# A change to a kernel

A Trainium2 kernel in raw Bass. Each change is traced through the code before it is run; then its result is given, and at the end why.

## The inputs

From the reference program:

~~~python
D_MODEL = 1024
BATCH = 1
SEQ = 256
DEPTH = 1
PLE_DIM = 256
SGU_CHUNK = 128
SGU_GROUPS = 8
SGU_WIDTH = D_MODEL
SGU_GROUP_DIM = SGU_WIDTH // SGU_GROUPS
ATT_HEADS = 16
HEAD_DIM = 64
ATT_WIDTH = ATT_HEADS * HEAD_DIM
MOBA_BLOCK = 256
MOBA_TOPK = 3
Q_CHUNK = 64
REL_BUCKETS = 32
REL_MAX_DIST = 1024
D_FF = 4 * D_MODEL
EPS = 1e-6
SPLITS = (SGU_WIDTH, SGU_WIDTH, ATT_WIDTH, ATT_WIDTH, ATT_WIDTH, D_MODEL, D_MODEL)
IN_COLS = sum(SPLITS)
_gather_blocks = jax.vmap(jax.vmap(lambda blocks, idx: blocks[idx]))
SSD_HEAD_DIM = 64
D_SSD = D_MODEL
SSD_HEADS = D_SSD // SSD_HEAD_DIM
SSD_GROUPS = 2
SSD_STATE = 128
CONV_K = 4
SSD_CHUNK = 128
CONV_CH = D_SSD + 2 * SSD_GROUPS * SSD_STATE
ATTN_HEAD_DIM = 64
D_ATTN = D_MODEL
ATTN_Q_HEADS = D_ATTN // ATTN_HEAD_DIM
ATTN_KV_HEADS = 2
Q_PER_KV = ATTN_Q_HEADS // ATTN_KV_HEADS
D_KV = ATTN_KV_HEADS * ATTN_HEAD_DIM
WINDOW = 128
ATTN_SCALE = ATTN_HEAD_DIM ** -0.5
D_MIX = D_SSD + D_ATTN
MOE_GROUPS = 8
TOP_K = 2
def setup_inputs(seed=0):
    out = dict(first_inputs(seed))
    for name, value in second_inputs(seed + 1).items():
        if name != "x":
            out[name + "_2"] = value
    return out
def setup_inputs(seed=0):
    import zlib
    import numpy as np
    out = dict(_drawn_inputs(seed))
    spreads = {}
    factors = {'ln_v_g': 3.988,
     'ln_v_b': 6.666,
     'norm_ple_g': 5.083,
     'conv_b_2': 2.727,
     'd_skip_2': 6.491,
     'ssd_norm_2': 3.778,
     'attn_sinks_2': 5.111,
     'attn_norm_2': 2.793,
     'norm_ffn_2': 4.178,
     'norm_final_2': 2.818}
    for name, (base, spread) in spreads.items():
        noise = np.random.default_rng([zlib.crc32(name.encode()), seed]).standard_normal(out[name].shape)
        drawn = base * np.exp(spread * noise) if base else spread * noise
        out[name] = __import__('jax').numpy.asarray(drawn.astype(out[name].dtype))
    for name, factor in factors.items():
        out[name] = (out[name] * factor).astype(out[name].dtype)
    return out
~~~

## The kernel

This version passes the check below. Parts that the changes do not touch are left out, as marked.

~~~python
from contextlib import ExitStack
import math
import numpy as np
import concourse.bass as bass
from concourse import mybir
F32 = mybir.dt.float32
F32R = mybir.dt.float32r
I32 = mybir.dt.int32
ALU = mybir.AluOpType
ACT = mybir.ActivationFunctionType
AX_X = mybir.AxisListType.X
P = 128
D = 1024
S = 256
MT = S // P
KT = D // P
HEADS, DH = 16, 64
GROUPS = 8
BUCKETS = 32
D_FF = 4096
FT = D_FF // P
LINE = 512
# ... lines 23 to 30 left out
EARLY = 26
# ... lines 32 to 47 left out
ROWS = {}
# ... lines 49 to 60 left out
def program(nc, x_in, p_in, norm_mix_g, w_in, w_sgu, b_sgu, ln_v_g, ln_v_b, rel_bias, w_out, norm_ffn_g,
            w_ff1, w_ff2, norm_ple_g, w_ple_gate, w_ple_proj, norm_final_g, norm_mix_2, w_in_2, conv_w,
            conv_b, dt_bias, a_log, d_skip, ssd_norm, attn_sinks, attn_norm, w_out_2, norm_ffn_2,
            w_router_group, w_router_expert, w_gate, w_up, w_down, norm_final, bucket_of_line, out):
    line_dram = nc.dram_tensor("bias_line", (HEADS, LINE), F32).ap()
# ... lines 66 to 82 left out
    with ExitStack() as ctx:
        def sb(name, shape, dt=F32):
            return ctx.enter_context(nc.sbuf_tensor(name, shape, dt))
        def sem(name):
            return ctx.enter_context(nc.semaphore(name))
        def in_turn(*phases):
            made = []
            for n, phase in enumerate(phases):
                with ExitStack() as place:
                    owner = ctx if n == len(phases) - 1 else place
                    made += [owner.enter_context(nc.sbuf_tensor(*one_of)) for one_of in phase]
            return made
        raw, w_split, h_lo, slots = in_turn(
            [("raw", [P, RAW, HALF], F32), ("w_split", [P, 2, 2, 2 * HALF], F32R), ("h_lo", [P, KT, S], F32R)],
            [("slots", [P, 6, 4096], F32)])
        h_hi, heT, pick_r, pick_g, put, gates_seen, hT = in_turn(
            [("h_hi", [P, KT, S], F32R)],
            [("heT", [P, 4, P], F32), ("pick", [P, MT, 4, SLOTS], F32R), ("pick_g", [P, MT, 4, SLOTS], F32),
             ("put", [P, MT, P], F32R), ("gates_seen", [P, S], F32)],
            [("hT", [P, KT, S], F32)])
        hid_hi, hid_lo, _, merged_lo, t_hi, t_lo, xeT, _, h_e, y_lo, y_hi, areas = in_turn(
            [("hid_hi", [P, FT, S], F32R), ("hid_lo", [P, FT, S], F32R)],
            [("below_merged", [P, 9, 2048], F32), ("merged_lo", [P, KT, S], F32R)],
# ... lines 106 to 114 stand in the diff
        above = sb("above", [P, P])
        ones = sb("ones", [P, P])
        one = sb("one", [P, 2])
        ffn_scale, mix_scale, neg_mix = sb("ffn_scale", [P, MT]), sb("mix_scale", [P, MT]), sb("neg_mix", [P, MT])
        att_scale = sb("att_scale", [P, MT])
        window = sb("window", [P, S])
        table = sb("table", [BUCKETS + 1, HEADS])
        stats = sb("stats", [P, 16])
        peak = sb("peak", [P, 4, 2])
        head_sum = sb("head_sum", [P, 4, 4])
        sink_e = sb("sink_e", [P, 4, 2])
        heads4 = sb("heads4", [P, 4, HEADS])
        neg_sink = sb("neg_sink", [P, HEADS])
        dtw_hi, dtw_lo = sb("dtw_hi", [P, KT, HEADS], F32R), sb("dtw_lo", [P, KT, HEADS], F32R)
        dts_all = sb("dts_all", [P, 16 * MT * HEADS])
        dtw = dts_all[:, 0:KT * HEADS].rearrange("p (k h) -> p k h", k=KT)
        iota = sb("iota", [P, SLOTS])
        count_i = sb("count_i", [P, NE + 1], I32)
        iota_i = count_i[:, 0:SLOTS]
        def area(n, k=1):
            return areas[:, n:n + k, :].rearrange("p a n -> p (a n)")
        def rows_area(n):
            return area(n).rearrange("p (m c) -> p m c", m=MT)
        def cols_area(n, tiles=KT):
            return area(n, tiles * S // 2048).rearrange("p (k t) -> p k t", k=tiles)
# ... lines 140 to 143 left out
        b_row = area(5)[:, 1024:2048].rearrange("p (g t) -> p g t", g=GROUPS)
        softT_flat = softT[:, :, :].rearrange("p b n -> p (b n)")
        bias = area(7, 2).rearrange("p (h j) -> p h j", h=HEADS)
        w_s = area(7)[:, 0:1024].rearrange("p (g s) -> p g s", g=GROUPS)
        w_sT = area(7)[:, 1024:2048].rearrange("p (g s) -> p g s", g=GROUPS)
        small_rows, final_rows = area(5)[0:NROWS, 0:P], area(5)[0:KT, P:2 * P]
        ln_vecs = rows_area(4)
        hid = area(9)
        final_g = area(8)[:, 0:D]
        xg = rows_area(7)
        p_rows = area(8)[:, 1024:1536].rearrange("p (m c) -> p m c", m=MT)
# ... lines 155 to 157 left out
        q2T, xraw, xc, sz = (cols_area(0), area(1, 2)[:, 0:CT * (S + TAPS - 1)].rearrange("p (c t) -> p c t", c=CT),
                             area(3, 2)[:, 0:CT * S].rearrange("p (c t) -> p c t", c=CT), rows_area(5))
        scale_row = area(6)[:, 0:S]
        xtok, xdt, y, att = rows_area(6), rows_area(7), rows_area(8), rows_area(9)
        k2T = area(4)[:, 1024:1536].rearrange("p (g t) -> p g t", g=2)
        v2 = area(4)[:, 1536:1792].rearrange("p (m c) -> p m c", m=MT)
        b_tok = area(4)[:, 1792:2048].rearrange("p (g n) -> p g n", g=2)
        dt_cols = area(3)[0:HEADS, 0:S]
# ... lines 166 to 172 stand in the diff
        routerw = area(4)[:, 512:512 + KT * (EG + NE)].rearrange("p (k n) -> p k n", k=KT)
        pick = pick_r[:, :, :, :].bitcast(F32)
        gate_of_slot = stats[:, 12:13]
        logits = area(3)[:, 0:144].rearrange("p (m e) -> p m e", m=MT)
        one_hot = area(3)[:, 1100:1100 + 768].rearrange("p (n m e) -> p n m e", n=6, m=MT)
        marks, above_b, ones_b = (area(3)[:, 1100 + 128 * n:1100 + 128 * n + 64].bitcast(mybir.dt.bfloat16) for n in range(3))
        marks = marks.rearrange("p (m e) -> p m e", m=MT)
        def routing(at, *dims):
# ... lines 181 to 183 left out
            return area(3)[:, at:at + n].rearrange(spec, m=MT, **dict(zip(letters, dims)))
        tops, below, firsts, chosen = routing(144, 9), routing(162, 9, EG), routing(306, 9), routing(324, 9, EG)
        rest, tops2, below2, firsts2, chosen2 = (routing(468, 9, EG), routing(612, 9), routing(630, 9, EG), routing(774, 9),
                                                 routing(792, 9, EG))
        steps, from_top, step_exp, group_exp = routing(936, EG), routing(952, EG), routing(968, EG), routing(984, EG)
        gate_sum, gate_one, gate_two = routing(1000, 1), routing(1002, 1), routing(1004, EG)
        banks = [ctx.enter_context(nc.psum_tensor(f"bank{b}", [P, 512], F32)) for b in range(8)]
        x_loaded, p_loaded, rows_loaded, ws_loaded = sem("x_loaded"), sem("p_loaded"), sem("rows_loaded"), sem("ws_loaded")
        ln_loaded, table_loaded, bucket_loaded, heads_loaded = (sem("ln_loaded"), sem("table_loaded"),
                                                                sem("bucket_loaded"), sem("heads_loaded"))
        dtw_loaded, router_loaded, line_stored, bias_loaded = (sem("dtw_loaded"), sem("router_loaded"),
                                                               sem("line_stored"), sem("bias_loaded"))
        gains_loaded, out_stored = sem("gains_loaded"), sem("out_stored")
        landed = [sem(f"half_landed{s}") for s in range(RAW)]
        w_rounded, w_ready = sem("w_rounded"), sem("w_ready")
        panel_done, emptied_a, emptied_d = sem("panel_done"), sem("emptied_by_scalar"), sem("emptied_by_vector")
        consts_made, ws_masked = sem("consts_made"), sem("ws_masked")
# ... lines 201 to 204 left out
        squares, mean_ready, root_ready, rstd_ready = sem("squares"), sem("mean_ready"), sem("root_ready"), sem("rstd_ready")
        xn_a, xn_d, turned, hT_a, hT_d = sem("xn_by_scalar"), sem("xn_by_vector"), sem("turned"), sem("hT_by_scalar"), sem("hT_by_vector")
# ... lines 207 to 222 left out
        diag_made, diag_taken, xde_ready, state_made, state_ready, off_made = (sem("diag_made"), sem("diag_taken"), sem("xde_ready"),
                                                                               sem("state_made"), sem("state_ready"), sem("off_made"))
        y_gated = sem("y_gated")
        t_made, t_rounded, t_ready, routed, route_max, route_exp, marks_ready, ranks_made, marks_done = (
            sem("t_made"), sem("t_rounded"), sem("t_ready"), sem("routed"), sem("route_max"), sem("route_exp"), sem("marks_ready"), sem("ranks_made"), sem("marks_done"))
        pair_landed = {(w, half): sem(f"{w}_{half}_landed") for w in ("gate", "odd_gate", "up", "down")
                       for half in range(2)}
        picked, gathered, xe_a, xe_d = sem("picked"), sem("gathered"), sem("xe_by_scalar"), sem("xe_by_vector")
        gated, upped, silu_ready, he_ready = sem("gated"), sem("upped"), sem("silu_ready"), sem("he_ready")
        he_turned, heT_ready, put_turned, put_ready = sem("he_turned"), sem("heT_ready"), sem("put_turned"), sem("put_ready")
        gate_kept, flags_made = sem("gate_kept"), sem("flags_made")
        inverse_ready = sem("inverse_ready")
        z_ready = sem("z_ready")
        b_turned, b_ready, off_taken, att_added = (sem("b_turned"), sem("b_ready"), sem("off_taken"), sem("att_added"))
# ... lines 237 to 265 left out
        def parts(p):
            k, n = shape(p)
            n += P if PANELS[p][0] == "kv2" else 0
            return [w_split[:, 1 - p % 2, i, 0:k * n].rearrange("p (k n) -> p k n", k=k) for i in range(2)]
        def expert_panel(w, e, odd):
# ... lines 271 to 276 stand in the diff
        def turns_before(t):
            return 4 * (t - (t > T_MERGED))
        BESIDE_2 = (("xbc", 1), ("xbc", 2), ("z", 0), ("z", 1))
        FIRST, SECOND = pair_of(AT["z", 0]), pair_of(AT["z", 1])
        X_MLP, X_PLE, X_OUT1, X_MIX2, X_MOE = 4, 8, 10, 14, 18
# ... lines 282 to 298 left out
        def load_rows(eng, names):
            for name in names:
                first, n = ROWS[name]
                src = row_sources[name]
                to = final_rows if name == "norm_final_g" else small_rows[first:first + n]
                if name == "norm_final_g":
                    src = norm_final_g.rearrange("(c p) -> c p", p=P)
                elif name == "conv_w":
# ... lines 307 to 316 left out
        def _(sp):
            sp.dma_start(x[:, :, :], x_in[0].rearrange("(m p) c -> p m c", p=P)).then_inc(x_loaded, 16)
            for q in range(2 * NP):
                p, (kind, j) = q // 2, PANELS[q // 2]
                k = shape(p)[0] // 2
                if q >= RAW:
                    sp.wait_ge(w_ready, q - RAW + 1)
                sp.dma_start(loaded(q),
                             panel_source(kind, j)[:, k * (q % 2):k * (q % 2) + k, :]).then_inc(landed[q % RAW], 16)
                if q == 0:
                    load_rows(sp, ("norm_mix_2", "conv_w", "conv_b", "ssd_norm", "attn_norm", "norm_ffn_2"))
                if q == 1:
                    sp.dma_start(table[0:BUCKETS, :], rel_bias).then_inc(table_loaded, 16)
                    sp.dma_start(area(6)[0:BUCKETS + 1, 0:LINE], bucket_of_line).then_inc(bucket_loaded, 16)
                    sp.dma_start(w_s, w_sgu[0].rearrange("g t s -> t g s")).then_inc(ws_loaded, 16)
                if q == 3:
                    sp.dma_start(ln_vecs[:, 0, :], ln_v_g.to_broadcast([P, D])).then_inc(ln_loaded, 16)
                    sp.dma_start(ln_vecs[:, 1, :], ln_v_b.to_broadcast([P, D])).then_inc(ln_loaded, 16)
                    sp.dma_start(b_row.rearrange("p g t -> p (g t)"),
                                 b_sgu.rearrange("a g t -> a (g t)").to_broadcast([P, D])).then_inc(ln_loaded, 16)
                if q == 11:
# ... lines 338 to 348 stand in the diff
                    for e in range(2):
                        if isinstance(i, int) and (w, i) == ("gate", 0):
                            sp.wait_ge(turned, turns_before(T_SSD) + 4)
                        elif isinstance(i, int) and (w, i, e) == ("up", 0, 0):
                            sp.wait_ge(w_ready, 2 * NP)
                        elif isinstance(i, int) and (w, i, e) in (("up", 0, 1), ("down", 0, 0)):
                            sp.wait_ge(panel_done, NP - 1)
                        elif isinstance(i, int) and (w, i) in (("down", 0), ("gate", 1)):
                            sp.wait_ge(panel_done, NP)
                        cond = {} if beyond is None else {"cond": tokens[e] > beyond}
                        sp.dma_start(expert_panel(w, e, odd)[:, part, :],
                                     weights[0, 2 * pair + e].rearrange("(p k) n -> p k n", p=P)[:, part, :],
                                     **cond).then_inc(pair_landed["odd_gate" if w == "gate" and odd else w, half], 16)
            def tokens_of(pair, e):
                return sp.value_load(count_i[0:1, bass.ds(2 * pair + e, 1)], min_val=0, max_val=S)
# ... lines 364 to 370 stand in the diff
                for i in (EARLY + 1, EARLY + 2):
                    next_load("up", i)
                    next_load("gate", i + 1)
                    next_load("down", i)
                next_load("up", EARLY + 3)
                next_load("down", EARLY + 3)
                for i in range(EARLY + 4, PAIRS - 1):
                    next_load("gate", i)
                    next_load("up", i)
                    next_load("down", i)
                for w in ("gate", "up", "down"):
                    next_load(w, PAIRS - 1)
# ... lines 383 to 388 stand in the diff
            with sp.If(fullest > SLOTS):
                with sp.Fori(1, PASSES) as r:
                    for w in ("gate", "up", "down"):
                        load(w, r * PAIRS, 0, 0, r * SLOTS)
                    load("gate", r * PAIRS + 1, 1, 1, r * SLOTS)
                    rest_of_pass(r * PAIRS, r * SLOTS)
            for n in range(2 * MT):
                m, part = n // 2, slice(512 * (n % 2), 512 * (n % 2) + 512)
                sp.wait_ge(out_ready, n + 1)
                sp.dma_start(out[0, P * m:P * m + P, part], xn[:, m, part]).then_inc(out_stored, 16)
            sp.wait_ge(out_stored, 32 * MT)
        @block.gpsimd
        def _(pool):
            link = linker(pool, pool_step)
            for made in (ident[:, :], window[:, :]):
# ... lines 404 to 406 left out
            nc.gpsimd.affine_select(out=ident[:, :], in_=ident[:, :], compare_op=ALU.not_equal, fill=1.0, base=0,
# ... lines 408 to 422 left out
            pool.dma_start(line_dram, soft[0:HEADS, :, :].rearrange("p a b -> p (a b)")[:, 0:LINE]).then_inc(line_stored, 16)
            pool.wait_ge(line_stored, 16)
            pool.wait_ge(sgu_mixed, 4)
            pool.dma_start(bias, bass.AP(line_dram.tensor, 0, [[1, P], [LINE, HEADS], [1, S]])).then_inc(bias_loaded, 16)
# ... lines 427 to 436 left out
            pool.wait_ge(turned, turns_before(T_MIX2) + 4)
# ... lines 438 to 454 left out
            for half in range(2):
                pool.wait_ge(x_ready, X_OUT1 + 2 * half + 2)
                for m in range(MT):
# ... lines 458 to 460 left out
                    nc.gpsimd.tensor_tensor(to, row, gain, ALU.mult).then_inc(t_made, 1)
# ... lines 462 to 465 left out
        def _(act):
            link = linker(act, act_step)
            act_ = nc.scalar.activation
            def sum_squares(src, n, squared, first=0):
                for i in range(D // n):
                    part = slice(n * i, n * i + n)
                    last = act_(squared[:, 0, part], src[:, 0, part], ACT.Square,
                                accum_out=stats[:, first + i:first + i + 1])
                last.then_inc(squares, 1)
# ... lines 475 to 487 left out
            def turn(t, places=range(4)):
                _, gain = TURNS[t]
                for b in places:
                    act.wait_ge(turned, turns_before(t) + b + 1)
                    for k in (2 * b, 2 * b + 1):
                        psum = turn_bank(t, b)[:, S * (k % 2):S * (k % 2) + S]
                        last = act_((hT if t == T_FFN2 else h_hi)[:, k, :], psum, ACT.Copy, scale=col(gain, k) if gain else 1.0)
                    last.then_inc(hT_a, 1)
            def split(*halves):
                for q in halves:
# ... lines 498 to 566 left out
            def round_merged(n, first, last_one, groups):
                act.wait_ge(merged, n)
                act_(merged_hi[:, first:last_one, :], sgbT[:, first:last_one, :], ACT.Copy, scale=0.5).then_inc(hT_a, groups)
            def head_turned(n):
# ... lines 571 to 573 left out
                act_(softT[:, n % 2, :], banks[6 + n % 2][:, 0:384], ACT.Copy).then_inc(softT_ready, 1)
# ... lines 575 to 680 left out
            act.wait_ge(heads_loaded, 64)
# ... lines 682 to 740 left out
            act_(rows_area(0)[:, 0, :], att[:, 0, :], ACT.Square, accum_out=stats[:, 0:1]).then_inc(squares, 1)
# ... lines 742 to 759 left out
            last.then_inc(squares, 1)
# ... lines 761 to 777 left out
            last.then_inc(squares, 1)
            norm(T_FFN2, MT)
            act.wait_ge(rstd_ready, norms[0])
            for m in range(MT):
                act.wait_ge(t_made, 3 + m)
# ... lines 783 to 787 left out
            def gather(couple, half, bank=0):
                act.wait_ge(gathered, 4 * couple + 2 * half + 1)
                act_(xeT[:, 4 * half:4 * half + 2].rearrange("p k o s -> p (k o s)"), banks[bank][:, :], ACT.Copy).then_inc(xe_a, 1)
            def experts(couple, odd, first=False, last=False):
                i = 2 * couple + odd
                closing = odd and last
                act.wait_ge(gated, 2 * i + 2)
                act_(h_e[:, :], banks[2][:, :], ACT.Silu).then_inc(silu_ready, 1)
                if odd and not last:
                    gather(couple + 1, 0)
                act.wait_ge(he_turned, i + 1)
                act_(heT[:, :, :].rearrange("p c s -> p (c s)"), banks[2][:, :], ACT.Copy).then_inc(heT_ready, 1)
                act.wait_ge(put_turned, i + 1)
                if not first:
                    act.wait_ge(ye_d, i)
                act_(gates_seen[:, :], banks[3][:, 0:S], ACT.Copy, accum_out=gate_of_slot).then_inc(gate_kept, 1)
                if odd and not last:
                    gather(couple + 1, 1)
                act.wait_ge(gate_kept, i + 1)
                for half in range(2):
                    if closing and half == 0:
                        act.wait_ge(half_downed, couple + 1)
                    else:
                        act.wait_ge(downed, 2 * i + 2)
                    act_(y_hi[:, 512 * half:512 * half + 512], banks[half][:, :], ACT.Copy, scale=gate_of_slot).then_inc(ye_a, 1)
# ... lines 813 to 838 left out
            act_(xn[:, 0, 512:], banks[5][:, :], ACT.Square, accum_out=stats[:, 2:3]).then_inc(squares, 1)
            norm(None, MT)
        @block.tensor
        def _(pe):
            mm, turn_tile = nc.tensor.matmul, nc.tensor.transpose
# ... lines 844 to 847 left out
            def turn(t, places=range(4)):
                src, _ = TURNS[t]
                for b in places:
                    for k in (2 * b, 2 * b + 1):
                        for m in range(MT):
                            at = S * (k % 2) + P * m
                            last = turn_tile(turn_bank(t, b)[:, at:at + P], src[:, m, P * k:P * k + P], ident[:, :])
                    last.then_inc(turned, 1)
            def hT_ready(t, k=KT - 1):
                pe.wait_ge(hT_d, 4 * t + k // 2 + 1)
            def product(psum, a, a_at, b, b_at, start, stop, shared=False):
                for n, (i, j) in enumerate(((0, 0), (0, 1), (1, 0))):
                    last = mm(psum, a[i][a_at], b[j][b_at], start=(start and n == 0), stop=(stop and n == 2),
# ... lines 861 to 906 left out
            def score_pair(j):
# ... lines 908 to 910 left out
                for e in range(2):
                    mm(banks[4 + e][:, P:384], qT[rows[e], j, P:S], kT[rows[e], j, :], start=True, stop=True)
                for e in range(2):
                    mm(banks[4 + e][:, 0:P], qT[rows[e], j, 0:P], kT[rows[e], j, 0:P], start=True, stop=True).then_inc(scored, 1)
            def turn_pair(j):
                if j:
                    pe.wait_ge(heads_kept, 2 * j)
                for e in range(2):
                    pe.wait_ge(inverse_ready, 2 * j + e + 1)
                    for c in range(3):
                        n = 3 * e + c
                        last = turn_tile(banks[6 + n // 4][:, P * (n % 4):P * (n % 4) + P], soft[:, e, P * c:P * c + P], ident[:, :])
                        if n in (3, 5):
                            last.then_inc(probs_turned, 1)
            def values_pair(j):
                pe.wait_ge(softT_ready, 2 * j + 2)
                for m, tokens in ((0, slice(0, S)), (1, slice(P, S))):
                    for e in range(2):
                        last = mm(banks[7][DH * e:DH * e + DH, S + tokens.start:2 * S], va[:, m, DH * (2 * j + e):DH * (2 * j + e) + DH],
# ... lines 930 to 932 left out
            def turn_probs(n):
# ... lines 934 to 936 left out
                for c in range(3):
                    last = turn_tile(banks[6 + n % 2][:, P * c:P * c + P], soft[:, n % 2, P * c:P * c + P], ident[:, :])
                last.then_inc(probs_turned, 1)
            def values(n, v, c0):
                pe.wait_ge(softT_ready, n + 1)
                bank, b = banks[6 + n % 2], n % 2
                mm(bank[:, 384:448], softT[:, b, 256:384], v[:, 0, c0:c0 + DH], start=True, stop=True)
                mm(bank[:, 448:512], softT[:, b, 0:128], v[:, 0, c0:c0 + DH], start=True, stop=False)
                mm(bank[:, 448:512], softT[:, b, 128:256], v[:, 1, c0:c0 + DH], start=False, stop=True).then_inc(heads_out, 1)
# ... lines 946 to 949 left out
            pe.wait_ge(rows_loaded, 16 * len(ROWS))
            turn_tile(banks[4][:, 0:NROWS], small_rows, ident[0:NROWS, 0:NROWS])
            turn_tile(banks[4][:, NROWS:NROWS + KT], final_rows, ident[0:KT, 0:KT]).then_inc(rows_turned, 1)
            turn(T_MIX, (1, 2))
            pe.wait_ge(cols_ready, 1)
            turn(T_MIX, (3,))
            whole("v", 0, T_MIX)
            pe.wait_ge(table_loaded, 16)
            pe.wait_ge(bucket_loaded, 16)
            pe.wait_ge(table_ones, 1)
            mm(banks[5][0:HEADS, 0:LINE], table[:, :], area(6)[0:BUCKETS + 1, 0:LINE], start=True, stop=True)\
                .then_inc(line_ready, 1)
            pe.wait_ge(ws_masked, 1)
            for g in range(GROUPS):
                last = turn_tile(banks[6 + g // 4][:, P * (g % 4):P * (g % 4) + P], w_s[:, g, :], ident[:, :])
            last.then_inc(ws_turned, 1)
# ... lines 966 to 971 left out
            for i in range(4):
                for g in (2 * i, 2 * i + 1):
                    for m in range(MT):
                        at = S * (g % 2) + P * m
                        last = mm(banks[4 + i][:, at:at + P], v_rows[:, m, P * g:P * g + P], w_sT[:, g, :], start=True, stop=True)
# ... lines 977 to 1010 left out
            for j in range(8):
                p = AT["ff2", j]
                if j == 3:
                    pe.wait_ge(p_loaded, 16)
                    for k in range(2):
                        for m in range(MT):
                            last = turn_tile(banks[0][:, S * k + P * m:S * k + P * m + P], p_rows[:, m, P * k:P * k + P], ident[:, :])
# ... lines 1018 to 1068 left out
            for m in range(MT):
                last = mm(banks[5][:, P * m:P * m + P], mix_scale[:, m:m + 1].to_broadcast([P, P]), ident[:, :], start=True, stop=True)
# ... lines 1071 to 1073 left out
            for m in range(MT):
                last = turn_tile(banks[4][:, S + HEADS * m:S + HEADS * m + HEADS], dt_cols[:, P * m:P * m + P],
                                 ident[0:HEADS, 0:HEADS])
# ... lines 1077 to 1095 left out
            mm(banks[7][:, 32:48], ones[:, :], a[:, 0, :], start=True, stop=True).then_inc(sums_made, 1)
            banks_empty(p)
            def score_pair_2(j):
# ... lines 1099 to 1102 left out
                for e in range(2):
                    mm(banks[4 + e][:, S:384], q2T[rows[e], j, 0:P], k2T[rows[e], j // 4, 0:P], start=True, stop=True)\
# ... lines 1105 to 1121 left out
            def project_out(j, first, last_one, quarters=range(4), fresh=None):
                p = AT["wo2", j]
                for k in (k for c in quarters for k in (2 * c, 2 * c + 1)):
# ... lines 1125 to 1128 left out
                    for m in range(MT):
                        ins = product(banks[4 + 2 * m + j % 2][:, :], h, (every, k, slice(P * m, P * m + P)),
                                      parts(p), (every, k, every), first and k == 0, last_one and k == KT - 1)
# ... lines 1132 to 1135 left out
            for m in range(MT):
                for g in range(SSD_G):
                    last = mm(banks[5][:, 256 * m + P * g:256 * m + P * g + P], xc[:, 8 + g, P * m:P * m + P],
# ... lines 1139 to 1143 left out
            for b in range(4):
# ... lines 1145 to 1148 left out
                for c in range(4):
                    last = turn_tile(x_turn_bank(b)[:, P * c:P * c + P], xc[:, 4 * half + c, P * m:P * m + P], ident[:, :])
# ... lines 1151 to 1156 left out
            for g in range(SSD_G):
                last = turn_tile(banks[5][:, P * g:P * g + P], xc[:, 8 + g, 0:P], ident[:, :])
            last.then_inc(b_turned, 1)
            def diagonal(m):
# ... lines 1161 to 1163 left out
                for n in range(HEADS):
                    if n % 4 == 0:
                        pe.wait_ge(decay_ready, 4 * m + n // 4 + 1)
                    last = mm(banks[SECOND + n // 8][:, DH * (n % 8):DH * (n % 8) + DH], decay[:, n, :],
                              xdt[:, m, DH * n:DH * n + DH], start=True, stop=True)
                last.then_inc(diag_made, 1)
            def segments(*places):
                for n in places:
# ... lines 1172 to 1174 left out
                    for i in range(4):
                        last = mm(banks[FIRST + n % 2][:, P * i:P * i + P], a[:, m, 4 * q + i:4 * q + i + 1].to_broadcast([P, P]),
# ... lines 1177 to 1189 left out
            for g in range(SSD_G):
                last = mm(banks[FIRST + g][:, :], b_tok[:, g, :], xde[:, 512 * g:512 * g + 512], start=True, stop=True)
# ... lines 1192 to 1196 left out
            for g in range(SSD_G):
                last = mm(banks[SECOND + g][:, :], xc[:, 10 + g, P:S], state[:, 512 * g:512 * g + 512], start=True, stop=True)
# ... lines 1199 to 1211 left out
            turn(T_FFN2, (0, 1))
            project_out(1, True, True, (2, 3))
            pe.wait_ge(router_loaded, 32)
            def route(half):
                pe.wait_ge(hT_d, 4 * T_FFN2 + half + 1)
                pe.wait_ge(hT_a, 4 * T_FFN2 + half + 1)
                for m in range(MT):
                    for k in range(4 * half, 4 * half + 4):
                        last = mm(banks[m][:, 0:72], hT[:, k, P * m:P * m + P], routerw[:, k, :], start=(k == 0), stop=(k == KT - 1))
                return last
            route(0)
            pe.wait_ge(x_ready, X_MIX2)
# ... lines 1224 to 1230 stand in the diff
            mm(ranks[:, 0:NE], above_b, marks[:, 0, :], start=True, stop=True)
            mm(ranks[:, NE:2 * NE], ones_b, marks[:, 0, :], start=True, stop=False)
            mm(ranks[:, NE:2 * NE], above_b, marks[:, 1, :], start=False, stop=True)
            mm(ranks[:, 2 * NE:3 * NE], ones_b, marks[:, 0, :], start=True, stop=False)
            mm(ranks[:, 2 * NE:3 * NE], ones_b, marks[:, 1, :], start=False, stop=True).then_inc(ranks_made, 1)
            def gather(couple, half, first_bank=0):
                for b in range(2):
                    for k in range(4 * half + 2 * b, 4 * half + 2 * b + 2):
                        for m in range(MT):
                            for t in (t_hi, t_lo):
                                last = mm(banks[first_bank + b][:, S * (k % 2):S * (k % 2) + S], t[:, m, P * k:P * k + P],
# ... lines 1242 to 1245 left out
            def scatter_half(half, m, closing=False):
                for y in (y_hi, y_lo):
                    last = mm(banks[4 + 2 * m + half][:, :], put[:, m, :], y[:, 512 * half:512 * half + 512],
# ... lines 1249 to 1255 left out
            def last_scatter(final):
# ... lines 1257 to 1260 left out
                    last = scatter_half(0, m, True)
                last.then_inc(half_scattered, 1)
                pe.wait_ge(ye_a, 4 * final + 4)
                pe.wait_ge(ye_d, 2 * final + 2)
# ... lines 1265 to 1271 stand in the diff
                for w, bank, done in (("gate", banks[2], gated), ("up", banks[3], upped)):
                    if w == "up" and not first_one:
                        pe.wait_ge(put_ready, i)
                    for k in range(KT):
                        if k % 4 == 0 and w == "gate":
                            pe.wait_ge(pair_landed["odd_gate" if odd else w, k // 4], 32 * (couple + 1))
                        elif k % 4 == 0:
# ... lines 1279 to 1285 stand in the diff
                    pe.wait_ge(ye_a, 2 * i)
                    pe.wait_ge(ye_d, i)
                if odd and not last_one:
                    pe.wait_ge(picked, couple + 2)
                    gather(couple + 1, 0)
                if not odd and not first_one:
                    scatter()
                pe.wait_ge(he_ready, i + 1)
                for c in range(4):
                    last = turn_tile(banks[2][:, P * c:P * c + P], h_e[:, :].rearrange("s (p c) -> s c p", c=4)[:, c, :], ident[:, :])
                last.then_inc(he_turned, 1)
                pe.wait_ge(picked_g, couple + 1)
                for m in range(MT):
                    last = turn_tile(banks[3][:, P * m:P * m + P], pick_g[:, m, 2 * odd:2 * odd + 2, :].rearrange("p e s -> p (e s)"),
                                     ident[:, :])
                last.then_inc(put_turned, 1)
                if odd and not last_one:
                    pe.wait_ge(xe_a, 2 * couple + 3)
                    pe.wait_ge(xe_d, 2 * couple + 3)
                    gather(couple + 1, 1)
                if odd:
                    scatter()
                pe.wait_ge(heT_ready, i + 1)
                if odd and not last_one:
                    pe.wait_ge(xe_a, 2 * couple + 4)
                    pe.wait_ge(xe_d, 2 * couple + 4)
                pe.wait_ge(pair_landed["down", 0], 32 * (i + 1))
                def down(c, half):
                    for e in range(2):
                        last = mm(banks[half][SLOTS * e:SLOTS * e + SLOTS, :], heT[:, c, SLOTS * e:SLOTS * e + SLOTS],
                                  expert_panel("down", e, odd)[:, c, 512 * half:512 * half + 512],
                                  start=(c == 0), stop=(c == 3))
                    return last
                for half in range(2):
                    down(0, half)
                down(1, 0)
                down(1, 1).then_inc(downed, 1)
                pe.wait_ge(pair_landed["down", 1], 32 * (i + 1))
                if odd and last_one:
                    for half in range(2):
                        down(2, half)
                        if half == 0:
                            down(3, 0).then_inc(half_downed, PAIRS // 2)
                        else:
                            down(3, 1).then_inc(downed, 1)
                else:
                    for half in range(2):
                        down(2, half)
                    down(3, 0)
                    down(3, 1).then_inc(downed, 1)
            def start_pass(first):
                pe.wait_ge(picked, first + 1)
                gather(first, 0)
# ... lines 1339 to 1345 stand in the diff
                    experts(first + j, 1)
                final = first + (PAIRS // 2 - 1)
                experts(final, 0)
                experts(final, 1, last_one=True)
                last_scatter(final)
# ... lines 1351 to 1357 left out
            with pe.If(fullest > SLOTS):
                with pe.Fori(1, PASSES) as r:
# ... lines 1360 to 1362 left out
        def _(dve):
# ... lines 1364 to 1367 left out
            def sum_squares(src, n, squared, first=1):
                for i in range(D // n):
                    part = slice(n * i, n * i + n)
                    last = nc.vector.tensor_tensor_reduce(squared[:, 1, part], src[:, 1, part], src[:, 1, part], 1.0, 0.0,
                                                          ALU.mult, ALU.add, stats[:, first + i:first + i + 1])
                link(last)
            def rstd(n_stats, width, in_halves=False):
                norms[0] += 1
                dve.wait_ge(squares, norms[0])
# ... lines 1377 to 1382 left out
            def turn(t, places=range(4)):
                _, gain = TURNS[t]
                for b in places:
                    if t == T_FFN2:
                        dve.wait_ge(turned, turns_before(t) + b + 1)
                    else:
                        dve.wait_ge(hT_a, 4 * t + b + 1)
                    for k in (2 * b, 2 * b + 1):
                        psum = turn_bank(t, b)[:, S * (k % 2):S * (k % 2) + S]
                        if t == T_FFN2:
                            last = ts(hT[:, k, :], psum, col(gain, k), None, ALU.mult)
                        elif gain:
# ... lines 1395 to 1398 left out
            def split(*halves):
                for q in halves:
# ... lines 1401 to 1418 left out
            def empty(kind, j):
                p = AT[kind, j]
                dve.wait_ge(panel_done, p + 1)
                for b, engine in enumerate(EMPTIED_BY[kind]):
# ... lines 1423 to 1429 left out
                    elif kind == "va":
                        ins = copy(va[:, b, half], bank[:, :])
                    elif kind == "wo":
                        ins = tt(x[:, b, half], bank[:, :], x[:, b, half], ALU.add)
                    elif kind == "kv2":
                        ins = tt(k2T, bank[:, :].rearrange("p (g t) -> p g t", g=2),
                                 scale_row.unsqueeze(1).to_broadcast([P, 2, S]), ALU.mult)
                    elif kind == "xbc":
# ... lines 1438 to 1441 left out
            def head_scores(n):
# ... lines 1443 to 1449 left out
                if n >= HEADS:
                    for part, m, to in ((slice(0, S), 1, 0), (slice(S, 384), 0, 1)):
                        last = nc.vector.tensor_tensor_reduce(soft[:, b, part], bank[:, part], mask if m else own, neg_mix[:, m:m + 1],
# ... lines 1453 to 1455 left out
                tt(soft[:, b, late], bank[:, late], mask, ALU.add)
                tt(soft[:, b, early], bank[:, early], own, ALU.add).then_inc(scores_taken, 1)
                dve.wait_ge(scores_taken, n + 1)
                nc.vector.tensor_reduce(peak[:, n % 4, 0:1], soft[:, b, late], AX_X, ALU.max, negate=True)
                nc.vector.tensor_reduce(peak[:, n % 4, 1:2], soft[:, b, early], AX_X, ALU.max, negate=True).then_inc(peak_ready, 1)
            def head_norm(n):
# ... lines 1462 to 1464 left out
                ts(soft[:, b, late], soft[:, b, late], head_sum[:, n % 4, 2:3], None, ALU.mult)
                ts(soft[:, b, early], soft[:, b, early], head_sum[:, n % 4, 3:4], None, ALU.mult).then_inc(inverse_ready, 1)
# ... lines 1467 to 1476 left out
            def merge(first, last_one):
                dve.wait_ge(heads_kept, 2 * last_one)
                tiles = slice(first, last_one)
                tt(sgbT[:, tiles, :], sgbT[:, tiles, :], uT[:, tiles, :], ALU.add).then_inc(merged, 1)
            def split_merged(first, last_one, groups):
                dve.wait_ge(hT_a, 4 * T_MERGED + last_one // 2)
# ... lines 1483 to 1489 left out
            nc.vector.memset(table[BUCKETS:BUCKETS + 1, :], 1.0).then_inc(table_ones, 1)
# ... lines 1491 to 1508 left out
            copy(soft[0:HEADS, :, :].rearrange("p a b -> p (a b)")[:, 0:LINE], banks[5][0:HEADS, :]).then_inc(line_copied, 1)
# ... lines 1510 to 1524 left out
            dve.wait_ge(ln_loaded, 48)
# ... lines 1526 to 1632 left out
            dve.wait_ge(squares, norms[0])
# ... lines 1634 to 1663 left out
            dve.wait_ge(heads_loaded, 64)
# ... lines 1665 to 1738 left out
            def decays(n):
# ... lines 1740 to 1742 left out
                tt(part, part, cbm[:, m, q // 2:q // 2 + 1, :].to_broadcast([P, 4, P]), ALU.mult).then_inc(decay_ready, 1)
# ... lines 1744 to 1751 left out
            def gate(m):
# ... lines 1753 to 1777 left out
            dve.wait_ge(squares, norms[0])
# ... lines 1779 to 1873 left out
            def choose(couple, at_pair, first=False):
                if not first:
                    dve.wait_ge(gathered, 4 * couple)
                    dve.wait_ge(picked_g, couple)
                at = bass.ds(at_pair * 4, 4)
                tt(pick_r[:, :, :, :], slots4, place[:, :, at].unsqueeze(3).to_broadcast([P, MT, 4, SLOTS]), ALU.is_equal).then_inc(picked, 1)
            def choose_gates(couple, at_pair):
                at = bass.ds(at_pair * 4, 4)
                dve.wait_ge(picked, couple + 1)
                tt(pick_g[:, :, :, :], pick, one_hot[:, 3][:, :, at].unsqueeze(3).to_broadcast([P, MT, 4, SLOTS]), ALU.mult).then_inc(picked_g, 1)
            def gather(couple, half, bank=1):
                dve.wait_ge(gathered, 4 * couple + 2 * half + 2)
                copy(xeT[:, 4 * half + 2:4 * half + 4].rearrange("p k o s -> p (k o s)"), banks[bank][:, :]).then_inc(xe_d, 1)
            def experts(couple, at_pair, odd, first=False, last=False):
                i = 2 * couple + odd
                if not odd and not last:
                    choose(couple + 1, at_pair + 1)
                dve.wait_ge(silu_ready, i + 1)
                dve.wait_ge(upped, 2 * i + 2)
                tt(h_e[:, :], banks[3][:, :], h_e[:, :], ALU.mult).then_inc(he_ready, 1)
                if odd and not last:
                    gather(couple + 1, 0)
                    gather(couple + 1, 1)
                    dve.wait_ge(put_turned, i + 1)
                    choose_gates(couple + 1, at_pair + 1)
                dve.wait_ge(gate_kept, i + 1)
                if not first:
                    dve.wait_ge(scattered, i)
                ts(put[:, :, :].rearrange("p m t -> p (m t)"), banks[3][:, 0:S], 0.0, None, ALU.is_gt).then_inc(put_ready, 1)
                for half in range(2):
                    dve.wait_ge(ye_a, 2 * i + half + 1)
                    last_part = stt(y_lo[:, 512 * half:512 * half + 512], banks[half][:, :], gate_of_slot,
                                    y_hi[:, 512 * half:512 * half + 512].bitcast(F32), ALU.mult, ALU.subtract)
                    if odd and last and half == 0:
                        last_part.then_inc(half_rounded, PAIRS // 2)
                last_part.then_inc(ye_d, 1)
# ... lines 1910 to 1973 left out
~~~

## The check

Each version is built for the chip and then run in the instruction-level simulator with its race detector on. The run must end, and the outputs must be finite and agree with the reference within bounds. A version can fail by a data race, a semaphore race, a deadlock, NaN or inf, wrong values, a read of memory that it has not written, or a refusal by the build. The simulator fills memory that was never written with NaN and refuses most reads of bytes that still belong to an earlier tile.

## Change 1, to the kernel above

~~~diff
--- before.py
+++ after.py
@@ -106,9 +106,9 @@
             [("t_hi", [P, MT, D], F32R), ("t_lo", [P, MT, D], F32R), ("xeT", [P, KT, 2, P], F32),
              ("routing", [P, 2048 + 512], F32), ("h_e", [P, FE], F32), ("y_lo", [P, D], F32R), ("y_hi", [P, D], F32R)],
             [("areas", [P, 10, 2048], F32)])
-        x = sb("x", [P, MT, D])
-        soft = sb("soft", [P, 2, 384])
-        softT = sb("softT", [P, 2, 384])
+        x, soft, softT, cbm_all, up_ahead = in_turn(
+            [("x", [P, MT, D], F32), ("soft", [P, 2, 384], F32), ("softT", [P, 2, 384], F32), ("cbm_all", [P, 512], F32)],
+            [("up_ahead", [P, 2, 2048], F32)])
         cols = sb("cols", [P, NROWS + KT])
         ident = sb("ident", [P, P])
         upper = sb("upper", [P, P])
@@ -166,7 +166,7 @@
         decay = area(1).rearrange("p (h l) -> p h l", h=HEADS)
         state = area(2)[:, 0:1024]
         xde = area(2)[:, 1024:2048]
-        cbm = sb("cbm_all", [P, 512])[:, :].rearrange("p (m g l) -> p m g l", m=MT, g=2)
+        cbm = cbm_all[:, :].rearrange("p (m g l) -> p m g l", m=MT, g=2)
         dts = dts_all[:, :].rearrange("p (n m h) -> p n m h", n=16, m=MT)
         t_all = rows_area(1)
         gains = rows_area(5)
@@ -271,6 +271,9 @@
             s = {"up": 0, "down": 2, "gate": 4}[w] + e
             place = area(6 + 2 * e, 2) if w == "gate" and not odd else slots[:, s, :]
             return place.rearrange("p (k n) -> p k n", k=4 if w == "down" else 8)
+        ahead_rows = up_ahead[:, :, :].rearrange("p e (k n) -> p e k n", k=4)
+        def rows_of(w, e, odd, k, ahead):
+            return ahead_rows[:, e, k, :] if ahead and w == "up" and k < 4 else expert_panel(w, e, odd)[:, k, :]
         TURNS = [(xn, "norm_mix_g"), (None, None), (x, "norm_ffn_g"), (x, "norm_ple_g"),
                  (x, "norm_mix_2"), (att, "attn_norm"), (y, "ssd_norm"), (x, "norm_ffn_2")]
         T_MIX, T_MERGED, T_FFN, T_PLE, T_MIX2, T_ATT, T_SSD, T_FFN2 = range(8)
@@ -338,11 +341,11 @@
                     for n, v in enumerate((dt_bias, a_log, d_skip, attn_sinks)):
                         sp.dma_start(heads4[:, n, :], v.to_broadcast([P, HEADS])).then_inc(heads_loaded, 16)
                     sp.dma_start(dtw[:, :, :], columns(w_in_2, 2560, HEADS)).then_inc(dtw_loaded, 16)
-            def load(w, i, pair, odd, beyond):
+            def load(w, i, pair, odd, beyond, halves=range(2)):
                 weights, used = {"gate": (w_gate, gated), "up": (w_up, upped), "down": (w_down, downed)}[w]
                 tokens = [None if beyond is None else tokens_of(pair, e) for e in range(2)]
                 rows = 2 if w == "down" else 4
-                for half in range(2):
+                for half in halves:
                     if not isinstance(i, int) or (w == "gate" and i > 1) or (w != "gate" and i > 0):
                         sp.wait_ge(used, 2 * i - (3 if w == "gate" else 1) + half)
                     part = slice(rows * half, rows * half + rows)
@@ -364,7 +367,12 @@
             def rest_of_pass(first, beyond):
                 def next_load(w, i):
                     load(w, first + i, i, i % 2, beyond)
-                with sp.Fori(0, EARLY // 2) as j:
+                if isinstance(first, int) and first == 0:
+                    for w, i, halves in (("gate", 2, (0, 1)), ("up", 1, (1,)), ("down", 1, (0, 1))):
+                        load(w, i, i, i % 2, beyond, halves)
+                    for w, i in (("gate", 3), ("up", 2), ("down", 2)):
+                        load(w, i, i, i % 2, beyond)
+                with sp.Fori(1 if isinstance(first, int) and first == 0 else 0, EARLY // 2) as j:
                     for n in (0, 1):
                         for w, ahead in (("gate", 2), ("up", 1), ("down", 1)):
                             load(w, 2 * j + n + ahead + first, 2 * j + n + ahead, (n + ahead) % 2, beyond)
@@ -383,6 +391,13 @@
             for w in ("gate", "up", "down"):
                 load(w, 0, 0, 0, None)
             load("gate", 1, 1, 1, None)
+            for e in (1, 0):
+                if e == 0:
+                    sp.wait_ge(turned, turns_before(T_FFN2) + 5)
+                    sp.wait_ge(t_made, 4)
+                    sp.wait_ge(squares, 8)
+                sp.dma_start(ahead_rows[:, e], w_up[0, 2 + e].rearrange("(p k) n -> p k n", p=P)[:, 0:4, :])\
+                    .then_inc(pair_landed["up", 0], 16)
             sp.wait_ge(marks_done, 1)
             fullest = sp.value_load(count_i[0:1, NE:NE + 1], min_val=0, max_val=S)
             rest_of_pass(0, 0)
@@ -1224,7 +1239,8 @@
             turn(T_FFN2, (2, 3))
             route(1).then_inc(routed, 1)
             for b in range(4):
-                mm(banks[4 + b][:, :], ident[:, :], x[:, b // 2, 512 * (b % 2):512 * (b % 2) + 512], start=True, stop=False)
+                last = mm(banks[4 + b][:, :], ident[:, :], x[:, b // 2, 512 * (b % 2):512 * (b % 2) + 512], start=True, stop=False)
+            last.then_inc(turned, 1)
             pe.wait_ge(marks_ready, 1)
             pe.wait_ge(flags_made, 2)
             ranks = banks[3]
@@ -1265,7 +1281,7 @@
                 for m in range(MT):
                     last = scatter_half(1, m, True)
                 last.then_inc(scattered, 1)
-            def experts(couple, odd, first_one=False, last_one=False):
+            def experts(couple, odd, first_one=False, last_one=False, ahead=False):
                 i = 2 * couple + odd
                 pe.wait_ge(xe_a, 2 * couple + 2)
                 pe.wait_ge(xe_d, 2 * couple + 2)
@@ -1279,7 +1295,7 @@
                             pe.wait_ge(pair_landed[w, k // 4], 32 * (i + 1))
                         for e in range(2):
                             last = mm(bank[SLOTS * e:SLOTS * e + SLOTS, :], xeT[:, k, odd, SLOTS * e:SLOTS * e + SLOTS],
-                                      expert_panel(w, e, odd)[:, k, :], start=(k == 0), stop=(k == KT - 1))
+                                      rows_of(w, e, odd, k, ahead), start=(k == 0), stop=(k == KT - 1))
                         if k % 4 == 3:
                             last.then_inc(done, 1)
                 if not first_one:
@@ -1339,7 +1355,7 @@
                 pe.wait_ge(marks_done, 1)
                 gather(first, 1, 2)
                 experts(first, 0, first_one=True)
-                experts(first, 1)
+                experts(first, 1, ahead=isinstance(first, int))
             def rest_of_pass(first):
                 with pe.Fori(1, PAIRS // 2 - 1) as j:
                     experts(first + j, 0)
~~~

### Trace

1. Diff in order.
   - Allocation: `x`, `soft`, `softT` and `cbm_all` become the first phase of an `in_turn`. `up_ahead` [P, 2, 2048] F32 is its last phase, over the same bytes.
   - `cbm` now views `cbm_all` from that phase.
   - `ahead_rows` [P, 2, 4, 512] and `rows_of` choose the operand for "up" rows k < 4.
   - `load` gains `halves`.
   - `rest_of_pass` on SP peels trip 0 when `first` is the int 0 and omits up 1, half 0.
   - SP issues two extra DMAs (e = 1, then e = 0) before `marks_done`, each incrementing `pair_landed["up", 0]` by 16.
   - PE increments `turned` once more, after the four identity matmuls into banks 4 to 7.
   - PE `experts` gets `ahead`, which is true only for `experts(first, 1)` with an int `first`.

2. Placement. `x` takes 8192 B, `soft` 3072, `softT` 3072 and `cbm_all` 2048, which is 16384 B in all. `up_ahead` takes 2 * 2048 * 4 = 16384 B. The last phase covers the first exactly, and later allocations gain no bytes. e = 0 lies on `x`, and e = 1 on `soft`, `softT` and `cbm_all`.

3. Shapes. The source `w_up[0, 2 + e].rearrange("(p k) n -> p k n", p=P)[:, 0:4, :]` is pair 1, expert e, rows 0 to 3, with 512 columns. `ahead_rows[:, e]` is [P, 4, 512]. The operand `ahead_rows[:, e, k, :]` is F32 [P, 512] in SBUF, like the `slots` rows it replaces. The operand is legal for PE.

4. Peeled loads. Old trip j = 0 gave gate 2, up 1, down 1, gate 3, up 2, down 2.
   - The peel issues gate 2, up 1 half 1 only, down 1, then gate 3, up 2, down 2. The loop resumes at j = 1 with gate 4, up 3, down 3.
   - Up 1 half 1 waits `upped` >= 2*1 - 1 + 1 = 2. Up 2 half 0 waits `upped` >= 3, which pair 1 posts after its k = 3.
   - A middle trip j = 5 loads gate 12, 13 and up 11, 12 as before. The last trip, j = 12, loads gate 26, 27 and up 25, 26, and the text after it continues from `EARLY + 1` = 27.
   - In a later pass `first` is not an int, so both the SP peel and PE `ahead` are off. The two sides agree.

5. Could the new `turned` increment disturb another wait? `turns_before(7)` = 4 * 6 = 24. The turns end at 28, and the new increment makes 29, which is `turns_before(T_FFN2) + 5`. The printed waits on `turned` use at most 28. Matmuls complete in program order, so 29 means all four identity reads of `x` are over.

6. Who else reads `x` before e = 0 overwrites it?
   - Pool multiplies rows of `x` by gains, 2 halves times MT, giving `t_made` 4, which is waited for.
   - ACT's squares are covered by `squares` 8 if the FFN2 norm is the eighth. The printed norms suggest mix, ffn, ple, final, mix 2, att, ssd, ffn 2.
   - DVE's `sum_squares` reads `src[:, 1, part]` and posts through `link`, not through `squares`. Whether DVE runs it for FFN2 is in lines left out, so no fault is claimed there.

7. Who reads the e = 1 bytes last? SP reaches that DMA after `panel_done` NP, waited for by "gate" 1. The last `wo2` product needs the turned `y`, which needs the decays that read `cbm`, and the attention heads that used `soft` and `softT`. `softT_flat` is used only in lines left out.

8. Can SP hang on the new waits? `turned` 29, `t_made` 4 and `squares` 8 come from PE, Pool and ACT work preceding the experts. The weights for that work were issued earlier, so no cycle shows.

9. The semaphore of the new DMAs. PE waits `pe.wait_ge(pair_landed[w, k // 4], 32 * (i + 1))` for "up". For i = 0, k = 0 the target is 32, and for i = 1, k = 0 it is 64. Totals in issue order:
   - `load("up", 0, ...)` half 0: e = 0 gives +16 and e = 1 gives +16, so 32.
   - The ahead loads: e = 1 gives +16 and e = 0 gives +16, so 64.
   - Up 2 half 0 then gives 96, for i = 2.

   The final sums match.

10. Can the 32 be made of other increments? Before the change, up 1 half 0 waited `upped` >= 1. PE posts that only after the i = 0 matmuls for k = 0 to 3, which follow its own wait for 32. The next increments on this semaphore therefore came strictly after the wait had been met by the right pair.

11. The new DMAs have no wait on `upped`. Between up 0 and ahead e = 1, SP waits only for `panel_done` NP - 1 and NP. Those concern `w_split` panels and say nothing about whether up 0 has landed. Ahead e = 0 adds `turned`, `t_made` and `squares`, and none of these follows from `pair_landed["up", 0]` either.

12. Does the shared SP queue order them? The Trainium skill's page on DMA bandwidth and descriptors says completion is not FIFO per issuing engine. It also says two DMAs in flight on one semaphore can fill each other's count, and calls for one semaphore per in-flight slot. Queue order does not close this.

13. A possible schedule: up 0 e = 0 lands (16), 8 of the 16 DMA engines finish their shares of up 0 e = 1 and of ahead e = 1 (32), and up 0 e = 1 is still in flight on the other 8. PE's wait for 32 passes, and its matmul reads `slots[:, 1, :]` rows 0 to 3 before they are complete. Other partial increments mix in the same way.

14. Does an earlier PE wait cover up 0 by another path? Before the i = 0 "up" wait, PE waits on `xe_a`, `xe_d` and `pair_landed["gate", ...]`. The gate semaphore counts other DMAs, and `marks_done` and `picked` come from routing. None of them observes up 0. The code handles the analogous case for gate 1, loaded before gate 0 is consumed, with a separate semaphore: `pair_landed["odd_gate" if w == "gate" and odd else w, half]`. The early "up" load has no such separation.

15. The 64 wait at i = 1 sums all four DMAs. The next increment, up 2 half 0, waits `upped` >= 3, after that wait. The fault is confined to the i = 0 wait.

16. Weighing. The missing order in steps 10 to 14 exists on every schedule, since nothing links the ahead increments to PE's wait for 32. A detector of ambiguous waits should report it even when timing delivers the right bytes. The DVE read of `x` in step 6 is only possible and rests on unseen lines. Values would likely be right if timing is kind, so the forecast is a semaphore race on `pair_landed["up", 0]`.

Verdict before the run: it fails with a semaphore race (chance of passing: 8 in 100).

### Result

The version failed with a semaphore race.

~~~text
SemaphoreRace: PE (I-8515) waits for semaphore $214 up_0_landed >= 32, which can be met by SP (I-264) (incremented it to 16), SP (I-266) (incremented it to 32) and also by SP (I-287) (incremented it to 48), SP (I-291) (incremented it to 64): on hardware the wait may pass after either.
~~~

## Trying a fix

Step 13 found it: PE's `up_0_landed >= 32` at i = 0 should count I-264 and I-266, the two up 0 DMAs. I-287 (e = 1) and I-291 (e = 0), the ahead DMAs reported at 48 and 64, are not ordered after them. SP must await those 32 first.

~~~diff
--- before.py
+++ after.py
@@ -392,4 +392,5 @@
                 load(w, 0, 0, 0, None)
             load("gate", 1, 1, 1, None)
+            sp.wait_ge(pair_landed["up", 0], 32)
             for e in (1, 0):
                 if e == 0:
~~~

Only up 0's two DMAs can make SP's 32, so both ahead increments come after the increments PE counts. The total stays 64 for i = 1, and up 2 still waits `upped` >= 3. No bytes are added. The new wait closes no cycle, since both DMAs are already issued. A hidden race over `x`, or a wrong `squares` 8, remains possible because those lines are left out. Chance of passing: 86 in 100.

The patched version passed the check.

The run confirms that the added SP wait clears the semaphore race and that no other fault stops the program in the simulator; the patched version was not run on a chip. It cures the fault: both ahead increments now follow the two that PE counts. It gives up the overlap of the ahead loads with up 0's first half in flight. The doubt about `x` and `squares` 8 was a stated guess at left-out lines.

## Why change 1 failed

A wait for at least a count tolerates an increment it did not count when that increment is ordered after the wait, or after the increments that the wait counted. In change 1 the two ahead increments had neither order, and the message names them as able to meet PE's wait for 32. The Trainium skill's DMA page says that two DMAs in flight on one semaphore can fill each other's count.

Before the change the first form held, through `upped` >= 1. The patch supplies the second.

By that page a chip would be exposed too: PE could multiply `slots` rows still in flight (not run).

The trace in hindsight. The forecast in the trace was right. Steps 10 to 14 decided it, and step 9's totals match the message.

Step 11's "SP waits only for `panel_done` NP - 1 and NP" holds when counted from the end of the whole up 0 load. Counted from half 0, whose DMAs the message names, it leaves out one wait: the branch for `("up", 0, 0)` runs again in half 1, so `sp.wait_ge(w_ready, 2 * NP)` also stands between. That wait observes nothing of up 0's landing, so the finding holds.

Step 6 (whether `squares` 8 and `t_made` 4 cover all readers of `x`) and step 7 (the uses of `softT_flat`) rested on left-out lines. The patched version keeps the overlay and those waits and passes, so the check found no race there and `squares` does reach 8. Which left-out lines supply that order stays unseen.

To carry over. When a prefetch is moved ahead of the consumer wait that used to gate it, check whether its DMA increments can fill an earlier pending wait on the same semaphore; if so, order the prefetch after that wait or after the increments that the wait counts (here the issuing engine waits for the earlier count first), or give the prefetch its own semaphore and recompute the later cumulative counts.
